# A change to a kernel

A Trainium2 kernel in Tile. Each change is traced through the code before it is run; then its result is given, and at the end why.

## The inputs

From the reference program:

~~~python
D_MODEL = 2048
BATCH = 1
SEQ = 256
DEPTH = 1
N_MEM = 256
HG_HEADS = 16
HG_KDIM = 128
HG_VDIM = 128
D_HG = HG_HEADS * HG_KDIM
D_HG_V = HG_HEADS * HG_VDIM
M2_HEADS = 32
M2_HEADDIM = 64
D_M2 = M2_HEADS * M2_HEADDIM
M2_GROUPS = 8
M2_DSTATE = 128
M2_CONV = 4
D_XBC = D_M2 + 2 * M2_GROUPS * M2_DSTATE
CHUNK = 64
XA_HEADS = 4
XA_HEADDIM = D_MODEL // XA_HEADS
D_FF = 5632
FFN_CONV = 3
NORM_EPS = 1e-6
M2_NORM_EPS = 1e-5
LB_FLOOR = 1e-30
IN_SPLITS = (D_HG, D_HG, D_HG_V, D_HG_V, D_M2, D_XBC, M2_HEADS, D_MODEL, D_MODEL)
N_IN = D_HG + D_HG + D_HG_V + D_HG_V + D_M2 + D_XBC + M2_HEADS + D_MODEL + D_MODEL
kernel_name = "hybrid_hgrn2_mamba2_gated_xattn_convglu"
_drawn_inputs = setup_inputs
def setup_inputs(seed: int = 0) -> dict:
    key = jax.random.key(seed)
    ks = jax.random.split(key, 32)
    L = DEPTH
    f32 = jnp.float32
    def nrm(k, shape, scale):
        return jax.random.normal(k, shape, f32) * scale
    dt0 = jnp.exp(jax.random.uniform(ks[8], (L, M2_HEADS), f32) * (math.log(0.1) - math.log(0.001))
                  + math.log(0.001))
    return {
        "x": nrm(ks[0], (BATCH, SEQ, D_MODEL), 1.0),
        "mem": nrm(ks[1], (BATCH, N_MEM, D_MODEL), 1.0),
        "mix_norm_g": 1.0 + nrm(ks[2], (L, D_MODEL), 0.02),
        "w_in": nrm(ks[3], (L, D_MODEL, N_IN), D_MODEL ** -0.5),
        "hg_lb_logits": 1.0 + nrm(ks[4], (L, D_HG), 0.3),
        "hg_norm_g": 1.0 + nrm(ks[5], (L, D_HG_V), 0.02),
        "m2_conv_w": nrm(ks[6], (L, M2_CONV, D_XBC), M2_CONV ** -0.5),
        "m2_conv_b": nrm(ks[7], (L, D_XBC), 0.02),
        "m2_dt_bias": dt0 + jnp.log(-jnp.expm1(-dt0)),
        "m2_A_log": jnp.log(jax.random.uniform(ks[9], (L, M2_HEADS), f32, 1.0, 16.0)),
        "m2_D": 1.0 + nrm(ks[10], (L, M2_HEADS), 0.1),
        "m2_norm_g": 1.0 + nrm(ks[11], (L, D_M2), 0.02),
        "w_branch_hg": nrm(ks[12], (L, D_HG_V, D_MODEL), D_HG_V ** -0.5),
        "w_branch_m2": nrm(ks[13], (L, D_M2, D_MODEL), D_M2 ** -0.5),
        "w_out": nrm(ks[14], (L, D_MODEL, D_MODEL), D_MODEL ** -0.5),
        "mem_norm_g": 1.0 + nrm(ks[15], (D_MODEL,), 0.02),
        "xa_norm_g": 1.0 + nrm(ks[16], (L, D_MODEL), 0.02),
        "xa_wq": nrm(ks[17], (L, D_MODEL, D_MODEL), D_MODEL ** -0.5),
        "xa_wkv": nrm(ks[18], (L, D_MODEL, 2 * D_MODEL), D_MODEL ** -0.5),
        "xa_wo": nrm(ks[19], (L, D_MODEL, D_MODEL), D_MODEL ** -0.5),
        "ffn_norm_g": 1.0 + nrm(ks[20], (L, D_MODEL), 0.02),
        "ffn_w_up": nrm(ks[21], (L, D_MODEL, 2 * D_FF), D_MODEL ** -0.5),
        "ffn_conv_w": nrm(ks[22], (L, FFN_CONV, D_FF), FFN_CONV ** -0.5),
        "ffn_conv_b": nrm(ks[23], (L, D_FF), 0.02),
        "ffn_w_down": nrm(ks[24], (L, D_FF, D_MODEL), D_FF ** -0.5),
        "final_norm_g": 1.0 + nrm(ks[25], (D_MODEL,), 0.02),
    }
def setup_inputs(seed=0):
    import zlib
    import numpy as np
    out = dict(_drawn_inputs(seed))
    spreads = {}
    factors = {'hg_norm_g': 5.746,
     'm2_conv_b': 4.096,
     'm2_norm_g': 6.069,
     'mem_norm_g': 8.0,
     'xa_norm_g': 8.0,
     'ffn_norm_g': 4.325,
     'ffn_conv_b': 6.233,
     'final_norm_g': 2.725}
    for name, (base, spread) in spreads.items():
        noise = np.random.default_rng([zlib.crc32(name.encode()), seed]).standard_normal(out[name].shape)
        drawn = base * np.exp(spread * noise) if base else spread * noise
        out[name] = __import__('jax').numpy.asarray(drawn.astype(out[name].dtype))
    for name, factor in factors.items():
        out[name] = (out[name] * factor).astype(out[name].dtype)
    return out
~~~

## The kernel

This version passes the check below. Parts that the changes do not touch are left out, as marked.

~~~python
from contextlib import ExitStack
import numpy as np
import concourse.bass as bass
import concourse.tile as tile
from concourse import mybir
from concourse._compat import with_exitstack
F32 = mybir.dt.float32
F32R = mybir.dt.float32r
I32 = mybir.dt.int32
U8 = mybir.dt.uint8
AF = mybir.ActivationFunctionType
ALU = mybir.AluOpType
AX = mybir.AxisListType
PSUM = bass.MemoryType.PSUM
DRAM = bass.MemoryType.DRAM
P = 128
T = 256
D = 2048
KD = D // P
FF = 5632
KF = FF // P
HEADS = 16
GROUPS = 8
EPS = 1e-6
M2_EPS = 1e-5
LN2 = 0.6931471805599453
LEVELS = (1, 2, 4, 8, 16, 32, 64)
PCOLS = {}
_off = 0
for _n, _w in (("mem_g", KD), ("mix_g", KD), ("xa_g", KD), ("ffn_g", KD),
               ("hg_g", KD), ("m2_g", KD), ("lb", KD), ("m2_cw", 128), ("m2_cb", 32),
               ("m2_d", KD), ("f_cw", KF * 3), ("f_cb", KF), ("dtb", 1), ("alog", 1)):
    PCOLS[_n] = (_off, _w)
    _off += _w
NPAR = _off
SMALL = 5
B = 32
NS = 6
FG = 10
NST = 7
def down_steps(half):
    rest = list(range(NST, KF // 2))
    if half:
        rest = rest[-4:] + rest[:-4]
    steps = []
    for s, ordinary in enumerate((3, 2, 1, 2, 1, 1, 1) if half else (2, 2, 2, 2, 2, 2, 1)):
        steps += [(False, rest.pop(0)) for _ in range(ordinary)] + [(True, s)]
    return steps + [(False, k) for k in rest]
MASKW = SMALL * B
CONSTW = P + T + P + B
@with_exitstack
def hybrid_trunk(ctx, tc, xT, memT, par, cst, msk, w_k0, w_ka, w_va, w_hg, w_hv, w_hog, w_ghg, w_bhg, w_dt,
                 w_z, w_m2, w_gm2, w_bm2, w_out, w_q, w_o, w_ug, w_uv, w_ut, w_dn, fin_g, outT):
    nc = tc.nc
    V, S, G, PE = nc.vector, nc.scalar, nc.gpsimd, nc.tensor
    cp = ctx.enter_context(tc.tile_pool(name="cp", bufs=1))
    dp = ctx.enter_context(tc.tile_pool(name="dp", bufs=1, space=DRAM))
    big = ctx.enter_context(tc.tile_pool(name="big", bufs=1))
    wp = ctx.enter_context(tc.tile_pool(name="wp", bufs=3))
    pj = ctx.enter_context(tc.tile_pool(name="pj", bufs=4, space=PSUM))
    pl = ctx.enter_context(tc.tile_pool(name="pl", bufs=2, space=PSUM))
    pm_ = ctx.enter_context(tc.tile_pool(name="pmisc", bufs=2, space=PSUM))
    pin = []
    def mm(*args, **kwargs):
        ins = PE.matmul(*args, **kwargs)
        if pin:
            tc.keep_in_program_order(ins)
    order = [w_ka[n] for n in range(KD - NS)]
    order += [w_hv[0, i] for i in range(4)] + [w_hog[0, i] for i in range(4)]
    for h in range(1, HEADS, 2):
        order += [w_hg[h - 1 + i // 2, i % 2] for i in range(4)]
        q = h // 4 + 1
        tok = w_ghg[h % 4 // 2] if q == HEADS // 4 else w_hog[q] if h % 4 == 1 else w_hv[q]
        order += [tok[i] for i in range(4)]
    order += [w_dt[0]] + [w_z[0, i] for i in range(4)] + [w_m2[0, i] for i in range(4)]
    for c in range(4):
        order += [w_ghg[c, i] for i in range(4) if c >= 2] + [w_bhg[c, i] for i in range(4)]
    for g in range(1, GROUPS):
        order += [w_z[g // 2, i] for i in range(4) if g % 2 == 0] + [w_m2[g, i] for i in range(4)]
    order += [w[c, i] for w in (w_gm2, w_bm2) for c in range(4) for i in range(4)]
    order += [w_out[n] for n in range(KD)]
    order += [w_q[n] for n in range(KD)]
    order += [w_va[g, i] for g in range(4) for i in range(4)]
    order += [w_o[n] for n in range(KD)]
    order += [w[p, i] for p in range(FG) for w in (w_uv, w_ug) for i in range(4)]
    order += [w_ut[c, i] for c in range(KF - 4 * FG) for i in range(2)]
    order += [w_dn[i, j] for i in range(2) for j in range(KF // 2)]
    sums = {len(order) - KF + KF // 2 * i + j for i in range(2)
            for j, (seven, _) in enumerate(down_steps(i)) if seven}
    AHEAD = 2
    WB = 5
    ready = []
    state = {"issued": 0, "used": 0}
    def halves(w, c, d, table=None):
        raw, cols, parts = w
        half = (cols // 256) * 128
        a, b = (0, half) if c < half else (half, cols)
        if c == a:
            hi = wp.tile([P, 1024], F32R, name="hi", bufs=WB)
            lo = wp.tile([P, 1024], F32R, name="lo", bufs=WB)
            parts.append((a, b, hi, lo))
        _, _, hi, lo = parts[-1]
        if table:
            with tc.tile_critical():
                nc.scalar.preload_act_table_set(table)
                S.copy(out=hi[:, c - a:d - a], in_=raw[:, c:d])
        else:
            S.copy(out=hi[:, c - a:d - a], in_=raw[:, c:d])
        V.tensor_tensor(out=lo[:, c - a:d - a], in0=raw[:, c:d],
                        in1=hi[:, c - a:d - a].bitcast(F32), op=ALU.subtract)
    def fetch(pool=wp, name="raw", bufs=3):
        src = order[state["issued"]]
        state["issued"] += 1
        w = (pool.tile([P, 2048], F32, name=name, bufs=bufs), src.shape[1], [])
        return src, w
    def issue():
        seven = state["issued"] in sums
        src, w = fetch()
        cols = w[1]
        nc.sync.dma_start(out=w[0][:, 0:cols], in_=src)
        if seven:
            ready.append(seven_forms(w[0]))
            return
        half = (cols // 256) * 128
        last = state["issued"] == len(order) - KF // 2 + 2
        halves(w, 0, half, "natural_log_exp_and_others" if last else None)
        halves(w, half, cols)
        ready.append(w[2])
    def seven_forms(raw):
        b11, b22, b12, b21 = [raw[:, 512 * i:512 * (i + 1)] for i in range(4)]
        forms = []
        def both(c, d):
            hi = wp.tile([P, 1024], F32R, name="hi", bufs=WB)
            lo = wp.tile([P, 1024], F32R, name="lo", bufs=WB)
            S.copy(out=hi[:, 0:d - c], in_=raw[:, c:d])
            V.tensor_tensor(out=lo[:, 0:d - c], in0=raw[:, c:d], in1=hi[:, 0:d - c].bitcast(F32),
                            op=ALU.subtract)
            forms.extend((hi[:, i:i + 512], lo[:, i:i + 512]) for i in range(0, d - c, 512))
# ... lines 139 to 148 left out
    def step():
        pin.append(True)
        for gen in list(background):
            if next(gen, False) is False:
                background.remove(gen)
        pin.pop()
    def drain():
        while background:
            step()
    def pause(n):
        for _ in range(n):
            yield True
    def prefetch(ahead):
        while state["issued"] < min(state["used"] + ahead, len(order)):
            issue()
    def weights():
        step()
        prefetch(1 + AHEAD)
        state["used"] += 1
        parts = ready.pop(0)
        return parts if state["used"] - 1 in sums else viewer(parts)
    def viewer(parts):
        def view(j, width):
            for a, b, hi, lo in parts:
                if a <= j * width < b:
                    o = j * width - a
                    return hi[:, o:o + width], lo[:, o:o + width]
        return view
    def hl_run(ps, parts, first, last, low_first=False):
        n = len(parts) - 1
        if low_first:
            for i, (_, wl, hl) in enumerate(parts):
                mm(ps[:, 0:T], lhsT=wl, rhs=hl[:, 0:T], start=first and i == 0, stop=False,
                   skip_group_check=True)
            for i, (wh, _, hl) in enumerate(parts):
                mm(ps, lhsT=wh, rhs=hl, start=False, stop=last and i == n, skip_group_check=True)
            return
        for i, (wh, _, hl) in enumerate(parts):
            mm(ps, lhsT=wh, rhs=hl, start=first and i == 0, stop=False)
        for i, (_, wl, hl) in enumerate(parts):
            mm(ps[:, 0:T], lhsT=wl, rhs=hl[:, 0:T], start=False, stop=last and i == n)
    def mm_run(ps, w, items, first, last, low_first=False):
        hl_run(ps, [(*w(j, P), hl) for j, hl in items], first, last, low_first)
    def project(hl):
        w = weights()
        ps = pj.tile([P, 512], F32, name="proj")
        mm_run(ps, w, [(k, hl[:, k, :]) for k in range(KD)], True, True, state["used"] % 2 == 0)
        return ps
    def project_tok(hl):
        ps = [pj.tile([P, 512], F32, name="proj") for _ in range(2)]
# ... lines 199 to 210 left out
    def join(pool, ps, out):
        tmp = pool.tile([P, T], F32, name="jt", bufs=2)
        S.copy(out=tmp, in_=ps[:, T:2 * T])
        V.tensor_tensor(out=out, in0=ps[:, 0:T], in1=tmp, op=ALU.add)
    def join_add(pool, ps, res, out):
        tmp = pool.tile([P, T], F32, name="jt", bufs=2)
        V.tensor_tensor(out=out, in0=ps[:, 0:T], in1=res, op=ALU.add)
        S.copy(out=tmp, in_=ps[:, T:2 * T])
        V.tensor_tensor(out=out, in0=out, in1=tmp, op=ALU.add)
    def split_scaled(dst, src, g):
        S.activation(out=dst[:, 0:T], in_=src, func=AF.Copy, scale=g)
        V.scalar_tensor_tensor(out=dst[:, T:2 * T], in0=src, scalar=g, in1=dst[:, 0:T].bitcast(F32),
                               op0=ALU.mult, op1=ALU.subtract)
    def split(dst, src):
        S.copy(out=dst[..., 0:T], in_=src)
        V.tensor_tensor(out=dst[..., T:2 * T], in0=src, in1=dst[..., 0:T].bitcast(F32), op=ALU.subtract)
    def rsqrt(out, ps, scale, eps_t):
        S.activation(out=out, in_=ps, func=AF.Ln, bias=eps_t, scale=scale)
        S.activation(out=out, in_=out, func=AF.Exp, scale=-0.5)
    def sumsq(pool, acc, src, first):
        if first:
            S.activation(out=acc, in_=src, func=AF.Square)
        else:
            sq = pool.tile([P, T], F32, name="sq", bufs=2)
            S.activation(out=sq, in_=src, func=AF.Square)
            V.tensor_tensor(out=acc, in0=acc, in1=sq, op=ALU.add)
    def row_rsqrt(pool, out, acc):
        ps = pm_.tile([P, 512], F32, name="misc")
        mm(ps[:, 0:T], lhsT=ones, rhs=acc, start=True, stop=True)
        rsqrt(out, ps[:, 0:T], 1.0 / D, eps_t)
    def col_rsqrt(out, acc):
        ps = pm_.tile([P, 512], F32, name="misc")
        for g in range(2):
            mm(ps[:, g:g + 1], lhsT=acc[:, g * P:(g + 1) * P], rhs=ones[:, 0:1],
                      start=True, stop=True)
        rsqrt(out, ps[:, 0:2], 1.0 / D, eps_t)
    def to_squares(yq, n, name):
        yd = dp.tile([n * B, T], F32, name=name, bufs=4)
        for b in range(P // B):
            G.dma_start(out=yd.rearrange("(n i) (b f) -> b i n f", i=B, b=P // B)[b],
                        in_=yq[b * B:(b + 1) * B, :].rearrange("i (n f) -> i n f", n=n))
        return yd
    def turned(pool, y, n, name):
        yq = pool.tile([P, 64 * n], F32, name="yq", bufs=2)
        V.transpose(out=yq, in_=y)
        return to_squares(yq, n, name)
    def in_order(x):
        return x.rearrange("p (b q t) -> p q b t", q=2, t=B)
    def split_in_order(dst, yc):
        hi, lo = [dst[:, o:o + T].rearrange("p (q b t) -> p q b t", q=2, t=B) for o in (0, T)]
        S.copy(out=hi, in_=in_order(yc))
        V.tensor_tensor(out=lo, in0=in_order(yc), in1=hi.bitcast(F32), op=ALU.subtract)
    s1 = big.tile([P, KD, 512], F32R, name="s1")
    s2 = big.tile([P, KD, 512], F32R, name="s2")
    par_t = cp.tile([P, NPAR], F32, name="par_t")
    cst_t = cp.tile([P, CONSTW], F32, name="cst_t")
    msk_t = cp.tile([P, MASKW], U8, name="msk_t")
    ones = cp.tile([P, P], F32, name="ones")
    both_eps = cp.tile([P, 2], F32, name="eps_t")
# ... lines 270 to 273 left out
    def pc(name, i=0, n=1):
        o, _ = PCOLS[name]
        return par_t[:, o + i:o + i + n]
# ... lines 277 to 280 left out
    kT_d = dp.tile([P, 8, T], F32, name="kT_d")
    h2_d = dp.tile([KD, P, T], F32, name="h2_d")
    rows_d = dp.tile([T, D], F32, name="rows_d")
    cum_d = dp.tile([32, T], F32, name="cum_d")
    r_mc = cp.tile([P, 2], F32, name="r_mc")
    with tc.tile_pool(name="st", bufs=1) as st:
        mraw = st.tile([P, KD, T], F32, name="mraw")
        xraw = big.tile([P, KD, T], F32, name="h")
        mski = st.tile([P, MASKW], I32, name="mski")
        macc = st.tile([P, T], F32, name="macc")
        xacc = st.tile([P, T], F32, name="xacc")
        r_mb = st.tile([P, T], F32, name="r_mb")
        r_xb = st.tile([P, T], F32, name="r_xb")
        nc.scalar.dma_start(out=par_t[:, 0:7 * KD], in_=par[:, 0:7 * KD])
        nc.scalar.preload_act_table_set("natural_log_exp_and_others")
        wps = pm_.tile([P, 512], F32, name="misc")
        for _ in range(8):
            mm(wps[:, 0:P], lhsT=ones, rhs=ones, start=True, stop=True)
        pss = [pj.tile([P, 512], F32, name="proj") for _ in range(4)] \
            + [pl.tile([P, 512], F32, name="lev") for _ in range(NS - 4)]
        W = NS * P
        def first_block(k, raw):
            split_scaled(s1[:, k, :], mraw[:, k, :], pc("mem_g", k))
            hi = wp.tile([P, 1024], F32R, name="hi", bufs=WB)
            lo = wp.tile([P, 1024], F32R, name="lo", bufs=WB)
            for c, d in ((0, W // 2), (W // 2, W)) if k < 2 else ((0, W),):
                S.copy(out=hi[:, c:d], in_=raw[:, c:d])
                V.tensor_tensor(out=lo[:, c:d], in0=raw[:, c:d], in1=hi[:, c:d].bitcast(F32),
                                op=ALU.subtract)
            sumsq(st, macc, mraw[:, k, :], k == 0)
            return hi, lo
        def column(n, k):
            c = slice(n * P, (n + 1) * P)
            return parts[k][0][:, c], parts[k][1][:, c], s1[:, k, :]
        parts = {}
        for kk in range(KD // 2):
            raw = st.tile([P, 2 * W], F32, name="raw0", bufs=4)
            if kk == 0:
                for k in range(2):
                    nc.sync.dma_start(out=mraw[:, k, :], in_=memT[:, k, :])
                    nc.sync.dma_start(out=raw[:, k * W:(k + 1) * W],
                                      in_=w_k0[kk, :, k * W:(k + 1) * W])
            else:
                nc.sync.dma_start(out=mraw[:, 2 * kk:2 * kk + 2, :], in_=memT[:, 2 * kk:2 * kk + 2, :])
                nc.sync.dma_start(out=raw, in_=w_k0[kk])
            for i in range(2):
                k = 2 * kk + i
                parts[k] = first_block(k, raw[:, i * W:(i + 1) * W])
                if k < KD - 4:
                    cols = [column(n, k) for n in range(NS)]
                    for n, (wh, _, hl) in enumerate(cols):
                        mm(pss[n], lhsT=wh, rhs=hl, start=k == 0, stop=False)
                    for n, (_, wl, hl) in enumerate(cols):
                        mm(pss[n][:, 0:T], lhsT=wl, rhs=hl[:, 0:T], start=False, stop=False)
        for n in range(NS):
            hl_run(pss[n], [column(n, k) for k in range(KD - 4, KD)], False, True)
        prefetch(AHEAD)
        def normed(r):
            for k in range(KD):
                u = st.tile([P, T], F32, name="u", bufs=2)
                V.scalar_tensor_tensor(out=u, in0=xraw[:, k, :], scalar=pc("mix_g", k),
                                       in1=r, op0=ALU.mult, op1=ALU.mult)
                split(s2[:, k, :], u)
                if k % 4 == 3 and k < KD - 1:
                    yield True
        keys = {}
        for n in range(KD):
            if n >= 8 and n % 4 == 0:
                y = st.tile([P, 1024], F32, name="raw0", bufs=4)
                for q, ps in enumerate(project_tok(s1)):
                    S.activation(out=y.rearrange("p (n q c) -> p q n c", q=2, c=B)[:, q],
                                 in_=ps.rearrange("p (n c) -> p n c", c=B), func=AF.Copy,
                                 scale=r_mc[:, q:q + 1])
                yq = st.tile([P, 1024], F32, name="raw0", bufs=4)
                V.transpose(out=yq, in_=y)
                keys[n // 4] = to_squares(yq, 16, "k_d")
            elif n < 8:
                ps = pss[n] if n < len(pss) else project(s1)
            if n == 0:
                row_rsqrt(st, r_mb, macc)
# ... lines 361 to 374 left out
            if n < 8:
                kt = st.tile([P, T], F32, name="kt", bufs=2)
# ... lines 377 to 380 left out
        lb = st.tile([P, 4, KD], F32, name="lb")
# ... lines 382 to 386 left out
        qsc = cp.tile([P, KD], F32, name="qsc")
# ... lines 388 to 392 left out
        lnl = cp.tile([P, KD], F32, name="lnl")
        nlnl = cp.tile([P, KD], F32, name="nlnl")
        V.tensor_scalar(out=lnl, in0=lb[:, 3], scalar1=-60.0 * LN2, scalar2=None, op0=ALU.add)
        V.tensor_scalar(out=nlnl, in0=lnl, scalar1=-1.0, scalar2=None, op0=ALU.mult)
    pm = big.tile([P, 2, D], F32, name="h")
    mx = ctx.enter_context(ExitStack())
    mp = mx.enter_context(tc.tile_pool(name="mp", bufs=1))
    ab = [mp.tile([P, 3 * P], F32, name=f"a{i}") for i in range(2)]
    for a in ab:
        G.memset(a, 0.0)
    def softplus_neg_abs(x, w, absolute=False):
        if not absolute:
            S.activation(out=w, in_=x, func=AF.Abs)
            x = w
        S.activation(out=w, in_=x, func=AF.Exp, scale=-1.0)
        S.activation(out=w, in_=w, func=AF.Ln, bias=1.0)
    def free(t, off, dims):
        return bass.AP(t.tensor, t.offset + off, [list(t.ap[0])] + [list(d) for d in dims])
    def hg_values():
        ps = project_tok(s2)
        v = mp.tile([P, 2, 512], F32, name="vc", bufs=2)
        for g in range(2):
            S.copy(out=v[:, g, :], in_=ps[g])
        return v
    def hg_gates():
        ps = project_tok(s2)
        w = mp.tile([P, 2, 512], F32, name="sz", bufs=2)
        sg = mp.tile([P, 2, 512], F32, name="sg", bufs=2)
        for g in range(2):
            S.activation(out=w[:, g, :], in_=ps[g], func=AF.Abs)
            S.activation(out=sg[:, g, :], in_=ps[g], func=AF.Relu, scale=-1.0)
        softplus_neg_abs(w, w, absolute=True)
        V.tensor_tensor(out=sg, in0=sg, in1=w, op=ALU.add)
        S.activation(out=sg, in_=sg, func=AF.Exp, scale=-1.0)
        return sg
    def hg_project(h):
        ps = project(s2)
        kq = mp.tile([P, 2, T], F32, name="kq", bufs=2)
        tmp = mp.tile([P, T], F32, name="jt", bufs=2)
        S.activation(out=tmp, in_=ps[:, T:2 * T], func=AF.Copy, scale=qsc[:, h:h + 1])
        V.scalar_tensor_tensor(out=kq[:, 1, :], in0=ps[:, 0:T], scalar=qsc[:, h:h + 1], in1=tmp,
                               op0=ALU.mult, op1=ALU.add)
        ps = project(s2)
        zz = mp.tile([P, 1, T], F32, name="sz", bufs=2)
        join(mp, ps, zz[:, 0, :])
        return kq, zz
    def split_turned(dst, yc, g):
        y = mp.tile([P, T], F32, name="jt", bufs=2)
        S.activation(out=y.rearrange("p (g b t) -> p g b t", b=P // B, g=2),
                     in_=yc.rearrange("p (b g t) -> p g b t", b=P // B, g=2), func=AF.Copy, scale=g)
        split(dst, y)
    def hg_scan(h, kq, zz, v, sg):
        hv = slice((h % 4) * P, (h % 4 + 1) * P)
        yield from pause(2 * (h % 2))
        w = mp.tile([P, 2, T], F32, name="w", bufs=1)
# ... lines 448 to 450 left out
        lf = mp.tile([P, T], F32, name="lf", bufs=1)
# ... lines 452 to 455 left out
        bb = mp.tile([P, 2, T], F32, name="bb", bufs=1)
# ... lines 457 to 459 left out
        t = mp.tile([P, T], F32, name="t", bufs=1)
# ... lines 461 to 463 left out
        ql = mp.tile([P, T // B, B + B // 2], F32, name="ql", bufs=1)
# ... lines 465 to 467 left out
        e = [mp.tile([P, 3, T], F32, name=f"e{j}", bufs=1) for j in range(2)]
        lev = {hw: e[i // 3][:, i % 3, :] for i, hw in enumerate(LEVELS[1:])}
        for j in range(2):
            for hw in LEVELS[1 + 3 * j:4 + 3 * j]:
# ... lines 472 to 477 left out
        ec = mp.tile([P, T], F32, name="ec", bufs=1)
# ... lines 479 to 491 left out
        lp = pl.tile([P, 512], F32, name="lev")
        ep = pl.tile([P, 512], F32, name="lev")
# ... lines 494 to 507 left out
        for g in range(2):
            for blk in range(P // B):
                t0 = g * P + blk * B
                mm(lp[blk * B:(blk + 1) * B, g * W1:(g + 1) * W1], lhsT=kq[:, 0, t0:t0 + B],
                          rhs=ql[:, t0 // B, :], start=True, stop=True)
            for i, hw in enumerate(LEVELS[1:SMALL]):
                o = 2 * W1 + (2 * i + g) * B
                for blk in range(P // B):
# ... lines 516 to 519 left out
        sm = mp.tile([P, 2, B], F32, name="sm", bufs=1)
# ... lines 521 to 539 left out
        ps = pm_.tile([P, 512], F32, name="misc")
# ... lines 541 to 543 left out
        y = mp.tile([P, T], F32, name="lf", bufs=1)
# ... lines 545 to 548 left out
        r = mp.tile([P, 4], F32, name="rt", bufs=2)
# ... lines 550 to 555 left out
        yc = mp.tile([P, T], F32, name="yc", bufs=2)
# ... lines 557 to 559 left out
    yh = big.tile([P, KD, 512], F32R, name="s1")
    vs, sgs = [hg_values()], [hg_gates()]
    for h in range(HEADS):
        background.append(hg_scan(h, *hg_project(h), vs[h // 4], sgs[h // 4]))
        if h % 2 and h // 4 + 1 == HEADS // 4:
            c = h % 4 // 2
            for g, ps in enumerate(project_tok(s2)):
                S.copy(out=pm[:, g, c * 512:(c + 1) * 512], in_=ps)
        elif h % 4 == 1:
# ... lines 569 to 571 left out
    dt_tok = mp.tile([P, 2, 32, 2], F32, name="dt_tok", bufs=1)
    cum_tok = mp.tile([P, 2, 32], F32, name="cum_tok", bufs=1)
    def m2_dt():
        ps = project(s2)
        rows = mp.tile([P, 2, T], F32, name="bb", bufs=1)
        raw, cum = rows[:, 0, :], rows[:, 1, :]
# ... lines 578 to 580 left out
        w = mp.tile([P, T], F32, name="lf", bufs=1)
# ... lines 582 to 584 left out
        an = mp.tile([P, 1], F32, name="an", bufs=1)
# ... lines 586 to 588 left out
        one = mp.tile([P, T], F32, name="jt", bufs=2)
        V.memset(one[0:32], 1.0)
        V.tensor_tensor_scan(out=cum[0:32], data0=one[0:32], data1=w[0:32], initial=0.0,
                             op0=ALU.mult, op1=ALU.add)
        nc.sync.dma_start(out=cum_d, in_=cum[0:32])
        background.append(m2_dt_rows(raw, cum))
    def m2_dt_rows(raw, cum):
        yield from pause(2)
        ps = pm_.tile([P, 512], F32, name="misc")
        for g in range(2):
            for o, x in ((0, raw), (64, cum)):
                ins = PE.transpose(ps[:, o + 32 * g:o + 32 * g + 32], x[0:32, g * P:(g + 1) * P],
                                   eye[0:32, 0:32])
                tc.keep_in_program_order(ins)
        V.tensor_copy(out=dt_tok, in_=free(ps, 0, [(32, 2), (1, 32), (0, 2)]))
        V.tensor_copy(out=cum_tok, in_=ps[:, 64:128].rearrange("p (g h) -> p g h", g=2))
    def m2_chunk(g, i):
        return 2 * g + i if i < 2 else (16 + g if i == 2 else 24 + g)
    def m2_gates():
        zt = mp.tile([P, 2, 512], F32, name="sg", bufs=2)
        for q, ps in enumerate(project_tok(s2)):
            S.copy(out=zt[:, q, :], in_=ps)
        return zt
    def m2_project(g):
        sz = mp.tile([P, 4, T], F32, name="sz", bufs=2)
        cb = mp.tile([P, 4, T], F32, name="vc", bufs=2)
        nc.sync.dma_start(out=cb, in_=cum_d[4 * g:4 * g + 4, :].partition_broadcast(P))
        for i in range(4):
            c = m2_chunk(g, i)
            ps = project(s2)
            raw = mp.tile([P, T], F32, name="t", bufs=1)
            join(mp, ps, raw)
# ... lines 621 to 628 left out
    def m2_scan(g, sz, cb, zt):
        yield from pause(1 + 2 * (g % 2) if g else 0)
        xc = mp.tile([P, 2 * T], F32, name=("w", "ql")[g % 2], bufs=1)
        xv = xc.rearrange("p (m i t) -> p i m t", i=2, t=B)
# ... lines 633 to 642 left out
        x = mp.tile([P, 2, T], F32, name="kq", bufs=2)
        G.dma_start(out=x, in_=yd.rearrange("(q p) c -> p q c", p=P))
        yield from pause(2)
        lm = [mp.tile([P, 2, 3 * P], F32, name=f"e{j}", bufs=1) for j in range(2)]
# ... lines 647 to 657 left out
        ps = pm_.tile([P, 512], F32, name="misc")
# ... lines 659 to 668 left out
        xd = mp.tile([P, 2, T], F32, name="bb", bufs=1)
# ... lines 670 to 674 left out
        yp = pm_.tile([P, 512], F32, name="misc")
# ... lines 676 to 682 left out
        y = mp.tile([P, 2 * T], F32, name="kq", bufs=2)
# ... lines 684 to 689 left out
        yt = mp.tile([P, 2, T], F32, name="bb", bufs=1)
        G.dma_start(out=yt, in_=yd.rearrange("(q p) c -> p q c", p=P))
        yield from pause(4 if g + 1 < GROUPS else 3)
        y = mp.tile([P, 2 * T], F32, name="kq", bufs=2)
        r = mp.tile([P, 4], F32, name="rt", bufs=2)
# ... lines 695 to 708 left out
        yc = mp.tile([P, 2, T], F32, name="yc", bufs=2)
        G.dma_start(out=yc, in_=yd.rearrange("(i p) t -> p i t", p=P))
        yield from pause(4 if g + 1 < GROUPS else 3)
        for i in range(2):
            dst, gn = ym[:, 2 * g + i, :], pc("m2_g", 2 * g + i)
# ... lines 714 to 721 left out
    def gate(name="sz"):
        ps = project_tok(s2)
        sg = mp.tile([P, 2, 512], F32, name=name, bufs=2)
        for g in range(2):
            S.activation(out=sg[:, g, :], in_=ps[g], func=AF.Sigmoid)
        return sg
# ... lines 728 to 730 left out
    for c in range(4):
        o = pm[:, :, c * 512:(c + 1) * 512]
        if c < 2:
            sg = o
            tc.keep_in_program_order(S.activation(out=o, in_=o, func=AF.Sigmoid))
        else:
            sg = gate()
        if c == 3:
# ... lines 739 to 742 left out
    ym = big.tile([P, KD, 512], F32R, name="s1")
# ... lines 744 to 747 left out
    def turn(c):
        for j in range(2):
            tp = pl.tile([P, 512], F32, name="lev")
            for i in range(2):
                for g in range(2):
                    n = 4 * c + 2 * j + i
                    ins = PE.transpose(tp[:, i * T + g * P:i * T + (g + 1) * P],
                                       pm[:, g, n * P:(n + 1) * P], eye)
                    tc.keep_in_program_order(ins)
            split(mg[:, 4 * c + 2 * j:4 * c + 2 * j + 2, :], tp.rearrange("p (n t) -> p n t", n=2))
    def turn_later(c, steps):
        yield from pause(steps)
        turn(c)
    def turn_off(c, y):
        ycs = []
        for j in range(2):
            yd = turned(mp, y[:, 2 * T * j:2 * T * (j + 1)], T // B, "x_d")
            yc = mp.tile([P, 2, T], F32, name="yc", bufs=2)
            G.dma_start(out=yc, in_=yd.rearrange("(i p) t -> p i t", p=P))
            ycs.append(yc)
        yield from pause(3)
        for j in range(2):
            for i in range(2):
                split_in_order(mg[:, 4 * c + 2 * j + i, :], ycs[j][:, i, :])
    sgs = [gate("sg" if c >= 2 else "sz") for c in range(4)]
    mg = big.tile([P, KD, 512], F32R, name="s2")
    for c in range(4):
        ps = project_tok(ym)
        sg = sgs[c]
        y = mp.tile([P, 4 * T], F32, name="vc", bufs=2)
        for g in range(2):
            V.tensor_tensor(out=sg[:, g, :], in0=ps[g], in1=sg[:, g, :], op=ALU.mult)
            o = pm[:, g, c * 512:(c + 1) * 512]
            if c == 3:
                V.tensor_tensor(out=o, in0=o, in1=sg[:, g, :], op=ALU.add)
            else:
                V.tensor_tensor(out=y.rearrange("p (n q c) -> p q n c", q=2, c=B)[:, g],
                                in0=o.rearrange("p (n c) -> p n c", c=B),
# ... lines 786 to 792 left out
    ap = xp.enter_context(tc.tile_pool(name="ap", bufs=1))
    h1 = big.tile([P, KD, T], F32, name="h")
    u2 = big.tile([P, KD, 512], F32R, name="s1")
    acc = ap.tile([P, T], F32, name="acc", bufs=1)
    pss = [pj.tile([P, 512], F32, name="proj") for _ in range(4)]
# ... lines 798 to 803 left out
    for n in range(KD):
        if n % 2 == 0:
            xr = ap.tile([P, 2, T], F32, name="xr", bufs=2)
            nc.sync.dma_start(out=xr, in_=xT[:, n:n + 2, :])
        ps = pss[n] if n < 4 else project(mg)
        join_add(ap, ps, xr[:, n % 2, :], h1[:, n, :])
        split_scaled(u2[:, n, :], h1[:, n, :], pc("xa_g", n))
        sumsq(ap, acc, h1[:, n, :], n == 0)
    r_qc = ap.tile([P, 2], F32, name="r_qc")
    col_rsqrt(r_qc, acc)
    qs_c = ap.tile([P, 2], F32, name="qs_c")
    V.tensor_scalar(out=qs_c, in0=r_qc, scalar1=512.0 ** -0.5, scalar2=None, op0=ALU.mult)
    m2s = big.tile([P, KD, 512], F32R, name="s2")
    pTs, pcs = [], []
    def attend(h, qT, kT):
        yield True
        y = ap.tile([P, 2 * T], F32, name="py", bufs=1)
        yv = y.rearrange("p (n q c) -> p q n c", q=2, c=B)
        for g in range(2):
            ps = pm_.tile([P, 512], F32, name="misc")
            hl_run(ps, [(qT[:, c, g * P:(g + 1) * P], qT[:, c, T + g * P:T + (g + 1) * P],
                         kT[:, c, :]) for c in range(4)], True, True)
            pr = ap.tile([P, T], F32, name="pr", bufs=2)
            join(ap, ps, pr)
            mxv = ap.tile([P, 4], F32, name="mxv", bufs=2)
# ... lines 829 to 837 left out
        yc = ap.tile([P, 2, T], F32, name="pc", bufs=4)
        G.dma_start(out=yc, in_=yd.rearrange("(m p) t -> p m t", p=P))
        pcs.append(yc)
    def weights_of(h):
        pT = pTs[0][:, h % 2 * 2:h % 2 * 2 + 2, :]
        for m in range(2):
            split_in_order(pT[:, m, :], pcs[h][:, m, :])
        pTs.append(pT)
    def first_weights():
        yield from pause(2)
        pTs.append(ap.tile([P, 4, 512], F32R, name="qT", bufs=1))
        weights_of(0)
    def weigh(h, v):
        for c in range(4):
            cs = slice(c * P, (c + 1) * P)
            ps = pm_.tile([P, 512], F32, name="misc")
            hl_run(ps, [(v[:, 2 * m, cs], v[:, 2 * m + 1, cs], pTs[h + 1][:, m, :]) for m in range(2)],
                   True, True)
            o = ap.tile([P, T], F32, name="o", bufs=2)
# ... lines 857 to 862 left out
    for h in range(4):
        kr = ap.tile([P, 4, T], F32, name="kr", bufs=1)
        kT = ap.tile([P, 4, 512], F32R, name="kH", bufs=2)
        if h < 2:
            nc.sync.dma_start(out=kr, in_=kT_d[:, 4 * h:4 * h + 4, :])
            S.copy(out=kT[:, :, 0:T], in_=kr)
            V.tensor_tensor(out=kT[:, :, T:2 * T], in0=kr, in1=kT[:, :, 0:T].bitcast(F32),
                            op=ALU.subtract)
        else:
            nc.sync.dma_start(out=kr, in_=keys[h].rearrange("(c p) t -> p c t", p=P))
            for c in range(4):
                split_in_order(kT[:, c, :], kr[:, c, :])
        qT = ap.tile([P, 4, 512], F32R, name="qT", bufs=1)
        for c in range(4):
            k = 4 * h + c
            if c % 2 == 0:
                mr = ap.tile([P, 2, T], F32, name="xr", bufs=2)
                nc.sync.dma_start(out=mr, in_=memT[:, k:k + 2, :])
            ps = project(u2)
            q = ap.tile([P, T], F32, name="o", bufs=2)
# ... lines 883 to 886 left out
    oh = big.tile([P, KD, 512], F32R, name="s1")
    background.append(first_weights())
    for h in range(4):
        ps = project_tok(m2s)
        v = ap.tile([P, 4, 512], F32R, name="kH", bufs=2)
# ... lines 892 to 898 left out
    u3 = big.tile([P, KD, 512], F32R, name="s2")
    acc = ap.tile([P, T], F32, name="acc", bufs=1)
    def residual(n):
        ht = ap.tile([P, T], F32, name="o", bufs=2)
        V.transpose(out=ht, in_=h1[:, n, :])
        nc.sync.dma_start(out=h2_d[n], in_=ht)
        split_scaled(u3[:, n, :], h1[:, n, :], pc("ffn_g", n))
        sumsq(ap, acc, h1[:, n, :], n == 0)
    def added(p, yc):
        yield from pause(4)
        for i in range(4):
            hv = h1[:, 4 * p + i, :].rearrange("p (q b t) -> p q b t", q=2, t=B)
            V.tensor_tensor(out=hv, in0=in_order(yc[:, i, :]), in1=hv, op=ALU.add)
            residual(4 * p + i)
            yield True
    for p in range(2):
        yq = ap.tile([P, 1024], F32, name="kr", bufs=1)
        for q, ps in enumerate(project_tok(oh)):
            V.transpose(out=yq.rearrange("p (n q r) -> p q n r", q=2, r=B)[:, q],
                        in_=ps.rearrange("p (n c) -> p n c", c=B))
        yd = to_squares(yq, 16, "o_d")
        yc = ap.tile([P, 4, T], F32, name="kH", bufs=2)
# ... lines 921 to 927 left out
    r_f = cp.tile([P, T], F32, name="r_f")
    row_rsqrt(ap, r_f, acc)
    xp.close()
    fp = ctx.enter_context(tc.tile_pool(name="fp", bufs=1))
    ha = fp.tile([P, KF - 24, 512], F32R, name="ha")
    hb = big.tile([P, 8, 512], F32R, name="h")
    hc = big.tile([P, KD, 512], F32R, name="s1")
    hid = [ha[:, i, :] for i in range(KF - 24)] + [hc[:, i, :] for i in range(KD)] \
        + [hb[:, i, :] for i in range(8)]
    fx = ctx.enter_context(ExitStack())
    fu = fx.enter_context(tc.tile_pool(name="fu", bufs=1))
    h2_sq = h2_d.rearrange("n (b i) t -> i (n b) t", i=B)
    def rows_out(name):
        yq = fu.tile([P, 1024], F32, name="yq", bufs=1)
        for q, ps in enumerate(project_tok(u3)):
            V.transpose(out=yq.rearrange("p (n q r) -> p q n r", q=2, r=B)[:, q],
                        in_=ps.rearrange("p (n c) -> p n c", c=B))
        return to_squares(yq, 16, name)
    def token_order(x):
        return x.rearrange("p (q b t) -> p q b t", q=2, t=B)
    def gated(c, g):
        gc = fu.tile([P, T], F32, name="gc", bufs=2)
        S.activation(out=gc, in_=g, func=AF.Identity, bias=pc("f_cb", c), scale=pc("f_cw", 3 * c + 2))
        for s in range(1, 3):
            V.scalar_tensor_tensor(out=gc[:, s:T], in0=g[:, 0:T - s],
                                   scalar=pc("f_cw", 3 * c + 2 - s), in1=gc[:, s:T],
                                   op0=ALU.mult, op1=ALU.add)
        S.activation(out=gc, in_=gc, func=AF.Gelu)
        V.tensor_tensor(out=gc, in0=gc, in1=r_f, op=ALU.mult)
        return gc
    def four(p, vd, gd):
        yield True
        vts, gts = [], []
        for j in range(2):
            for name, d, ts in (("gt", gd, gts), ("vt", vd, vts)):
                t = fu.tile([P, 2, T], F32, name=name, bufs=2)
                G.dma_start(out=t, in_=d[j * T:(j + 1) * T, :].rearrange("(i p) t -> p i t", p=P))
                ts.append(t)
        yield from pause(3)
        for i in range(4):
            c = 4 * p + i
            g = fu.tile([P, T], F32, name="g", bufs=1)
            V.tensor_tensor(out=token_order(g), in0=in_order(gts[i // 2][:, i % 2, :]),
                            in1=token_order(r_f), op=ALU.mult)
            gc = gated(c, g)
            V.tensor_tensor(out=token_order(gc), in0=token_order(gc),
                            in1=in_order(vts[i // 2][:, i % 2, :]), op=ALU.mult)
            split(hid[c], gc)
            if i < 3:
                yield True
    def residual_rows(i):
        if 2 <= i < 18:
            b, n = (i - 2) // 2, i % 2 * (D // 2)
            nc.scalar.dma_start(
                out=rows_d[b * B:(b + 1) * B, n:n + D // 2].rearrange("i (n c) -> i n c", c=B),
                in_=h2_sq[:, n // B:n // B + D // 2 // B, b * B:(b + 1) * B])
    for p in range(FG):
        residual_rows(2 * p)
        vd = rows_out("v_d")
        residual_rows(2 * p + 1)
        background.append(four(p, vd, rows_out("g_d")))
    for c in range(4 * FG, KF):
        ps = project(u3)
        g = fu.tile([P, T], F32, name="g", bufs=1)
        join(fu, ps, g)
        V.tensor_tensor(out=g, in0=g, in1=r_f, op=ALU.mult)
        gc = gated(c, g)
        ps = project(u3)
        up = fu.tile([P, T], F32, name="yq", bufs=1)
        join(fu, ps, up)
        V.tensor_tensor(out=gc, in0=gc, in1=up, op=ALU.mult)
        split(hid[c], gc)
    drain()
    fx.close()
    fd = ctx.enter_context(tc.tile_pool(name="fd", bufs=1))
    xs = big.tile([P, NST, 3, 256], F32R, name="s2")
    def inputs(k, g):
        return hid[k][:, g * P:(g + 1) * P], hid[k][:, T + g * P:T + (g + 1) * P]
    def input_forms(s):
        k = 2 * s
        tmp = fd.tile([P, 4, 512], F32, name="c")
        a, d = ha[:, k:k + 2, 0:T], ha[:, k:k + 2, T:2 * T]
        V.tensor_tensor(out=tmp[:, 0:2, 0:T], in0=a.bitcast(F32), in1=d.bitcast(F32), op=ALU.add)
        a11, a21, a12, a22 = [tmp[:, i, j * P:(j + 1) * P] for i in range(2) for j in range(2)]
        y1, x2, x4, y3 = [tmp[:, 2, j * P:(j + 1) * P] for j in range(4)]
        for out, p, q in ((y1, a21, a22), (x2, a11, y1), (x4, a12, x2), (y3, a21, a11)):
            V.tensor_tensor(out=out, in0=p, in1=q, op=ALU.subtract)
        three = tmp[:, 2, 0:3 * P].rearrange("p (j t) -> p j t", j=3)
        S.copy(out=xs[:, s, :, 0:P], in_=three)
        V.tensor_tensor(out=xs[:, s, :, P:2 * P], in0=three, in1=xs[:, s, :, 0:P].bitcast(F32),
                        op=ALU.subtract)
        S.copy(out=ha[:, k, P:T], in_=y3)
        V.tensor_tensor(out=ha[:, k, T + P:2 * T], in0=y3, in1=ha[:, k, P:T].bitcast(F32),
                        op=ALU.subtract)
    def mm_tok(ps, x, w, start=False, stop=False):
        mm(ps, lhsT=x[0], rhs=w[0], start=start, stop=False)
        mm(ps, lhsT=x[0], rhs=w[1], start=False, stop=False)
        mm(ps, lhsT=x[1], rhs=w[0], start=False, stop=stop)
    def last_sums(b, c0, c1):
        return own[c0 // T][:, 0:T] if b == 3 else acc[b]
    rows = outT.rearrange("(g p) c -> p g c", p=P)
    ss = fd.tile([P, 2, 5], F32, name="ss")
    for i in range(2):
        steps = down_steps(i)
        acc = [pj.tile([P, 512], F32, name="proj") for _ in range(4)]
        own = [pl.tile([P, 512], F32, name="lev") for _ in range(2)] \
            + [pm_.tile([P, 512], F32, name="misc") for _ in range(2)]
        if i:
            acc, own = own, acc
        for j, (seven, q) in enumerate(steps):
            if i == 1 and 4 <= j < 8:
                o = first[:, j - 4, :]
                V.tensor_tensor(out=o, in0=o, in1=gr[:, j % 2 * 512:j % 2 * 512 + 512], op=ALU.mult)
            if j == 10 * i:
                gr = fd.tile([P, 1024], F32, name="gr")
                nc.sync.dma_start(out=gr, in_=fin_g[i:i + 1, :].partition_broadcast(P))
            last = i == 1 and j >= len(steps) - 2
            if i == 0:
                for s in range(NST):
                    if j == 3 * s:
                        input_forms(s)
            w = weights()
            if last and j < len(steps) - 1:
                held = w, q
            elif last:
                V.tensor_tensor(out=c[:, 3, :], in0=acc[3], in1=c[:, 3, :], op=ALU.add)
                for b, c0, c1 in ((0, 0, 512), (1, 0, 512), (2, 0, 512), (3, 0, 256), (3, 256, 512)):
                    ps = last_sums(b, c0, c1)
                    for x, p in (held, (w, q)):
                        for k in range(2):
                            wh, wl = x(2 * k + b % 2, 512)
                            mm_tok(ps, inputs(2 * p + k, b // 2), (wh[:, c0:c1], wl[:, c0:c1]),
                                   start=b == 3 and p == held[1] and k == 0, stop=p == q and k == 1)
            elif seven:
                y1, x2, x4 = [(xs[:, q, n, 0:P], xs[:, q, n, P:2 * P]) for n in range(3)]
                a11, y3 = inputs(2 * q, 0), inputs(2 * q, 1)
                a12, a22 = inputs(2 * q + 1, 0), inputs(2 * q + 1, 1)
                one = dict(start=q == 0, stop=q == NST - 1)
                mm_tok(own[0], a11, w[0], **one)
                mm_tok(acc[1], x4, w[1])
                mm_tok(own[3], y3, w[2], **one)
                mm_tok(acc[0], a12, w[3])
                mm_tok(own[2], x2, w[4], **one)
                mm_tok(own[1], y1, w[5], **one)
                mm_tok(acc[2], a22, w[6])
            else:
                for k in range(2):
                    for b in range(4):
                        mm_tok(acc[b], inputs(2 * q + k, b // 2), w(2 * k + b % 2, 512),
                               start=j == 0 and k == 0,
                               stop=j == len(steps) - (3 if i == 1 and b == 3 else 1) and k == 1)
            if seven and q == NST - 1:
                c = fd.tile([P, 4, 512], F32, name="c") if i == 0 else \
                    big.tile([P, 4, 512], F32, name="h")
                S.copy(out=c[:, 0, :], in_=own[0])
                V.tensor_tensor(out=c[:, 2, :], in0=own[2], in1=c[:, 0, :], op=ALU.subtract)
                V.tensor_tensor(out=c[:, 1, :], in0=own[1], in1=c[:, 2, :], op=ALU.add)
                V.tensor_tensor(out=c[:, 2, :], in0=own[3], in1=c[:, 2, :], op=ALU.add)
                V.tensor_tensor(out=c[:, 3, :], in0=own[1], in1=c[:, 2, :], op=ALU.add)
                for b in range(4):
                    hr = fd.tile([P, 512], F32, name="hr", bufs=2)
                    o = 1024 * i + b % 2 * 512
                    nc.sync.dma_start(out=hr, in_=rows_d[b // 2 * P:(b // 2 + 1) * P, o:o + 512])
                    V.tensor_tensor(out=c[:, b, :], in0=c[:, b, :], in1=hr,
                                    op=ALU.subtract if b == 2 else ALU.add)
        if i == 0:
            for b in range(4):
                g, n = b // 2, b % 2
                V.tensor_tensor(out=c[:, b, :], in0=acc[b], in1=c[:, b, :],
                                op=ALU.subtract if b == 2 else ALU.add)
                S.activation(out=acc[b], in_=c[:, b, :], func=AF.Square,
                             accum_out=ss[:, g, n:n + 1])
            first = c
    def then(ins):
        tc.keep_in_program_order(ins)
    two = wp.tile([P, 4, 512], F32, name="raw", bufs=3)
    for b, c0, c1, slot in ((0, 0, 512, 2), (1, 0, 512, 3), (2, 0, 512, 2), (3, 0, 256, 3),
                            (3, 256, 512, 4)):
        g, n = b // 2, b % 2
        o = c[:, b, c0:c1]
        ps = last_sums(b, c0, c1)
        then(V.tensor_tensor(out=o, in0=ps, in1=o, op=ALU.subtract if b == 2 else ALU.add))
        then(S.activation(out=ps, in_=o, func=AF.Square, accum_out=ss[:, g, slot:slot + 1]))
        then(V.tensor_tensor(out=two[:, b, c0:c1], in0=o, in1=gr[:, n * 512 + c0:n * 512 + c1],
                             op=ALU.mult))
        if slot == 3 and g == 0 or slot == 3 and c1 == T:
            r = fd.tile([P, 3], F32, name="r", bufs=2)
            then(V.tensor_reduce(out=r[:, 0:1], in_=ss[:, g, 0:3 + g], axis=AX.X, op=ALU.add))
            then(V.tensor_scalar(out=r[:, 1:2], in0=r[:, 0:1], scalar1=1.0 / D, scalar2=EPS,
                                 op0=ALU.mult, op1=ALU.add))
        if n == 1 and (g == 0 or slot == 4):
            s = r[:, 2:3]
            then(S.activation(out=s, in_=ss[:, g, slot:slot + 1], func=AF.Ln, bias=r[:, 1:2],
                              scale=1.0 / D))
            then(S.activation(out=s, in_=s, func=AF.Exp, scale=-0.5))
            one = first[:, 2 * g:2 * g + 2, :]
            x, y = two[:, 2 * g, :], two[:, 2 * g + 1, :]
            if g == 0:
                then(S.activation(out=one, in_=one, func=AF.Copy, scale=s))
                then(V.tensor_scalar(out=two[:, 0:2, :], in0=two[:, 0:2, :], scalar1=s, scalar2=None,
                                     op0=ALU.mult))
            else:
                then(V.tensor_scalar(out=y, in0=y, scalar1=s, scalar2=None, op0=ALU.mult))
                then(S.activation(out=x, in_=x, func=AF.Copy, scale=s))
                then(V.tensor_scalar(out=one, in0=one, scalar1=s, scalar2=None, op0=ALU.mult))
            nc.sync.dma_start(out=rows[:, g, 1536:2048], in_=y)
            (nc.scalar if g else nc.sync).dma_start(out=rows[:, g, 1024:1536], in_=x)
            nc.sync.dma_start(out=rows[:, g, 0:1024].rearrange("p (n c) -> p n c", n=2), in_=one)
def _cols(w):
    k, n = w.shape
    return np.ascontiguousarray(
        w.reshape(k // P, P, n // P, P).transpose(2, 1, 0, 3)).reshape(n // P, P, k)
def _toks(w):
    k, n = w.shape
    return np.ascontiguousarray(
        w.reshape(4, k // (4 * P), P, n // 512, 512).transpose(3, 0, 2, 1, 4)
    ).reshape(n // 512, 4, P, 2048)
def _vec(v):
    return np.asarray(v).reshape(-1, P).T
def _tokens(x):
    return np.ascontiguousarray(np.asarray(x).reshape(T, KD, P).transpose(2, 1, 0))
def _layout(inp):
# ... lines 1150 to 1153 left out
    swap = np.arange(D).reshape(GROUPS, 2, P // B, B).transpose(0, 2, 1, 3).ravel()
    xs = _cols(cut(10240, 2048)).reshape(GROUPS, 2, P, 2048)
    b = _cols(cut(12288, 1024))[:, None]
    c = _cols(cut(13312, 1024))[:, None]
# ... lines 1158 to 1164 left out
    out[:4] = out[:4].reshape(2, 2, P, 2, 1024).transpose(3, 0, 2, 1, 4).reshape(4, P, 2048)
    dn = inp["ffn_w_down"][0].reshape(KF // 2, 2, P, 2, 2, 512).transpose(3, 0, 1, 4, 2, 5)
    dn = np.stack([np.stack([dn[i, q][[0, 1, 0, 1], [0, 1, 1, 0]] if seven else
                             dn[i, q].reshape(4, P, 512) for seven, q in down_steps(i)])
                   for i in range(2)])
    par = np.zeros((P, NPAR), f)
    def put(name, a):
        o, w = PCOLS[name]
        par[:a.shape[0], o:o + w] = a
# ... lines 1174 to 1182 left out
    put("m2_d", _vec(np.repeat(inp["m2_D"][0], 64)))
    put("f_cw", inp["ffn_conv_w"][0].T.reshape(KF, P, 3).transpose(1, 0, 2).reshape(P, KF * 3))
    put("f_cb", _vec(inp["ffn_conv_b"][0]))
    put("dtb", inp["m2_dt_bias"][0].reshape(32, 1))
# ... lines 1187 to 1194 left out
    cst[:, P + T + P:] = np.tile(np.eye(B, dtype=f), (P // B, 1))
# ... lines 1196 to 1198 left out
    return {
# ... lines 1200 to 1202 left out
        "w_bhg": _toks(inp["w_branch_hg"][0]), "w_dt": _cols(dt),
        "w_z": _toks(cut(8192, 2048)[:, swap]), "w_m2": np.concatenate([xs, b, c], 1), "w_gm2": _toks(cut(16416, 2048)),
        "w_bm2": _toks(inp["w_branch_m2"][0]), "w_out": out,
        "w_q": _cols(inp["xa_wq"][0]), "w_o": np.concatenate([_toks(inp["xa_wo"][0][:, :1024]).reshape(8, P, D), _cols(inp["xa_wo"][0][:, 1024:])]),
        "w_ug": _toks(up[:, :up_to]), "w_uv": _toks(up[:, FF:FF + up_to]),
        "w_ut": np.stack([_cols(up[:, up_to:FF]), _cols(up[:, FF + up_to:])], 1),
        "w_dn": np.ascontiguousarray(dn.transpose(0, 1, 3, 2, 4)).reshape(2, KF // 2, P, 2048),
        "fin_g": np.asarray(inp["final_norm_g"], f).reshape(2, 1024),
    }
def kernel(**inputs):
# ... lines 1213 to 1217 left out
    for name, a in arrays.items():
        feed[f"in_{name}"] = np.ascontiguousarray(a)
        args.append(nc.dram_tensor(f"in_{name}", a.shape, mybir.dt.from_np(a.dtype),
                                   kind="ExternalInput").ap())
    out = nc.dram_tensor("out", (T, D), F32, kind="ExternalOutput").ap()
# ... lines 1223 to 1227 left out
~~~

## The check

Each version is built for the chip and then run in the instruction-level simulator with its race detector on. The run must end, and the outputs must be finite and agree with the reference within bounds. A version can fail by a data race, a semaphore race, a deadlock, NaN or inf, wrong values, a read of memory that it has not written, or a refusal by the build. The simulator fills memory that was never written with NaN and refuses most reads of bytes that still belong to an earlier tile. Tile gives a tile its slot at its first write; tiles of one tag take their slots in the order in which the code first writes them, while other ready work may be reordered; a deadlock over slots is found when the kernel is built.

## Change 1, to the kernel above

~~~diff
--- before.py
+++ after.py
@@ -37,13 +37,13 @@
 B = 32
 NS = 6
 FG = 10
-NST = 7
+NST = 7, 9
 def down_steps(half):
-    rest = list(range(NST, KF // 2))
+    rest = list(range(NST[half], KF // 2))
     if half:
         rest = rest[-4:] + rest[:-4]
     steps = []
-    for s, ordinary in enumerate((3, 2, 1, 2, 1, 1, 1) if half else (2, 2, 2, 2, 2, 2, 1)):
+    for s, ordinary in enumerate((3, 1, 1, 1, 1, 1, 1, 0, 0) if half else (2, 2, 2, 2, 2, 2, 1)):
         steps += [(False, rest.pop(0)) for _ in range(ordinary)] + [(True, s)]
     return steps + [(False, k) for k in rest]
 MASKW = SMALL * B
@@ -1000,7 +1000,7 @@
     drain()
     fx.close()
     fd = ctx.enter_context(tc.tile_pool(name="fd", bufs=1))
-    xs = big.tile([P, NST, 3, 256], F32R, name="s2")
+    xs = big.tile([P, NST[1], 3, 256], F32R, name="s2")
     def inputs(k, g):
         return hid[k][:, g * P:(g + 1) * P], hid[k][:, T + g * P:T + (g + 1) * P]
     def input_forms(s):
@@ -1043,8 +1043,8 @@
                 nc.sync.dma_start(out=gr, in_=fin_g[i:i + 1, :].partition_broadcast(P))
             last = i == 1 and j >= len(steps) - 2
             if i == 0:
-                for s in range(NST):
-                    if j == 3 * s:
+                for s in range(NST[1]):
+                    if j == (3 * s if s < NST[0] else 3 * s - 6):
                         input_forms(s)
             w = weights()
             if last and j < len(steps) - 1:
@@ -1062,7 +1062,7 @@
                 y1, x2, x4 = [(xs[:, q, n, 0:P], xs[:, q, n, P:2 * P]) for n in range(3)]
                 a11, y3 = inputs(2 * q, 0), inputs(2 * q, 1)
                 a12, a22 = inputs(2 * q + 1, 0), inputs(2 * q + 1, 1)
-                one = dict(start=q == 0, stop=q == NST - 1)
+                one = dict(start=q == 0, stop=q == NST[i] - 1)
                 mm_tok(own[0], a11, w[0], **one)
                 mm_tok(acc[1], x4, w[1])
                 mm_tok(own[3], y3, w[2], **one)
@@ -1076,7 +1076,7 @@
                         mm_tok(acc[b], inputs(2 * q + k, b // 2), w(2 * k + b % 2, 512),
                                start=j == 0 and k == 0,
                                stop=j == len(steps) - (3 if i == 1 and b == 3 else 1) and k == 1)
-            if seven and q == NST - 1:
+            if seven and q == NST[i] - 1:
                 c = fd.tile([P, 4, 512], F32, name="c") if i == 0 else \
                     big.tile([P, 4, 512], F32, name="h")
                 S.copy(out=c[:, 0, :], in_=own[0])
~~~

### Trace

1. The hunks, in order.
   - `NST = 7, 9` becomes a tuple. `down_steps` takes `NST[half]`, and half 1 gets ordinary counts `(3, 1, 1, 1, 1, 1, 1, 0, 0)`. This alters `sums`, `_layout`'s `dn` packing and the half 1 step sequence.
   - `xs` grows to `[P, 9, 3, 256]`, pool `big`, tag `s2`.
   - `input_forms(s)` now runs for s = 0..8, with s = 7, 8 at j = `3 * s - 6`. It writes `xs[:, s]`, `ha[:, 2s, ...]` and the tag `c` scratch.
   - `stop=q == NST[i] - 1` changes on the `own` banks.
   - The `c` evacuation condition becomes `q == NST[i] - 1`.

2. Step lists, run by hand (O = ordinary, S = seven).
   - Half 0: rest = 7..21 (15 entries), and the ordinary counts sum to 13. The list is O7 O8 S0 O9 O10 S1 O11 O12 S2 O13 O14 S3 O15 O16 S4 O17 O18 S5 O19 S6 O20 O21. That is 22 steps, with S6 at j = 19.
   - Half 1: rest = 9..21 rotated to 18, 19, 20, 21, 9..17 (13 entries), and the counts sum to 9. The list is O18 O19 O20 S0 O21 S1 O9 S2 O10 S3 O11 S4 O12 S5 O13 S6 S7 S8 O14 O15 O16 O17. That is again 22 steps, with S8 at j = 17.
   - Each half covers q = 0..21 once. `w_dn` is reshaped with KF // 2 = 22, which agrees. The printed `_layout` line picks blocks by the same `down_steps(i)`, so packed weights and `sums` agree.

3. Is a seven's input form ready before its use? Half 0 forms: s = 0..6 at j = 0, 3, ..., 18, used at 2, 5, 8, 11, 14, 17, 19. The added s = 7 falls at j = 15 and s = 8 at j = 18, both in half 0. They are used in half 1 at j = 16 and 17. Every `xs[:, q]` for q = 0..8 is written in code before it is read, and the `s` loop runs only when `i == 0`. No unwritten slice is read.

4. Does the in-place write destroy an operand that half 0 still wants? `S.copy(out=ha[:, k, P:T], in_=y3)` replaces the second token group of `hid[14]` (s = 7) and `hid[16]` (s = 8), and the lo part goes likewise. Half 0 treats q = 7 and 8 as ordinary and needs the originals: `inputs(2 * q + k, b // 2)` reads hid[14], hid[15] at j = 0 and hid[16], hid[17] at j = 1. The overwrites are emitted at j = 15 and j = 18, so those matmuls come earlier in code and Tile adds the write-after-read dependency. Half 1 has no ordinary step with q below 9, because its `rest` starts at `NST[1]`. This closes on the step list. Had the forms been emitted at j = 0, values would be wrong.

5. Index range. `ha` has KF - 24 = 20 slices, and s = 8 takes `ha[:, 16:18]`, inside. `hid[i]` for i below 20 is `ha[:, i, :]`, so y3 lands where `inputs(2 * q, 1)` reads it. `hid[17]` is untouched, so a12 and a22 remain.

6. `xs` size: 9 · 3 · 256 · 4 = 27,648 B per partition. Tag `s2` is sized by its largest tile, `[P, KD, 512]`, at 32,768 B. Nothing grows. The slot passes from `u3`, whose last readers are the projections before the down phase.

7. The scratch `c` (pool `fd`, one slot): at j = 15 forms 5 and 7 both take it, and at j = 18 forms 6 and 8 do. Each `tmp` has its last read inside its own call, so the next waits only on finished V and S work. The half 0 result `c` shares this tag and is first written at j = 19, after form 8 at j = 18. Could a form come after `first` holds the slot? The latest is j = 18, so no.

8. Half 1's `c` is `big.tile(..., name="h")`, the slot of `hb`, which holds hid[36..43], that is q = 18..21. In half 1 these are read at j = 0, 1, 2 and 4, while `c` is first written at j = 17. All readers of `hb` precede it, so no cycle over the slot. `c` exists before j = 21, where `c[:, 3, :]` is used.

9. PSUM groups in half 1. `start=j == 0 and k == 0` falls on O18 for all four `acc` banks, before S0 adds to any of them. `own` starts at q = 0 (j = 3) and stops at q = 8 (j = 17). Each `own` bank is a separate tile, so one group's start clears no other group's bits; the Trainium skill's PSUM page says a first matmul clears the whole bank × quadrants. `acc[3]` stops at j = 22 - 3 = 19, which is O15, an ordinary step, so that stop is reached. `own[0]` and `own[1]` are restarted at j = 21 by the `b == 3` branch, after the j = 17 evacuation. In half 0 `own` stops at q = 6 and the evacuation matches.

10. The last two steps. `last` covers j = 20 and 21 and is tested before `seven`. They are O16 and O17, so `x(2 * k + b % 2, 512)` calls a viewer, as needed. Three adjacent sevens at 15..17 do not reach this region.

11. Do adjacent sevens jam `hi`/`lo` (WB = 5) or `raw` (3)? Part of `seven_forms` is left out. Seven forms of 512 need at least four 1024-wide tiles, so S6, S7, S8 want twelve or more while five exist. A later tile waits for the one five earlier. The matmuls that free it need only their own step's forms, and nothing on V or S that they need follows the waiting copy, since `input_forms` belongs to half 0. The earlier mix of a seven, an ordinary and a seven already exceeded five. Four fit in five, so a step's own tiles never wait on themselves if each form is split once; the left-out lines hold that count, and they are unchanged. At the end, `held` keeps two `hi` tiles and O17 two more, four of five. This costs time, not progress.

12. The table preload: `last` in `issue` marks the entry at index len(order) - 21, half 1's j = 1, which is O19. It is not a seven, so the early return does not skip it.

13. Values. In half 1 two more pairs go through the seven-product form. The identity is unchanged: q = 7, 8 use the same `y1, x2, x4, y3` and weight forms. Rounding grows slightly, with operands still split into hi and lo. The sum sets for half 0 stay as before.

14. Weighing: the riskiest new access is the in-place write of `ha[:, 14]` and `ha[:, 16]`, closed by O7 and O8 standing at j = 0, 1 against forms at j = 15, 18. The next is the run of three sevens over five slots, which should only stall. No fault was found, and the remaining doubt lies in unseen slot use and error bounds. The forecast is a pass.

Verdict before the run: it passes the check (chance of passing: 90 in 100).

### Result

The version passed the check. It also gave the right result on a Trainium2 chip.

## Why change 1 passed

A near version deadlocked:

~~~text
DeadlockException: Deadlock detected!
Tile c_19361 (needed by I-19362, InstTensorTensor from kernel.py::1010) is waiting for a slot of tag 'c' (without tag= or offset=, a tile's tag is its name) of pool 'fd' (bufs=1); all of that tag's slots are held by c_19343.
Tile hr_20169 (needed by I-20170, InstDMACopy from kernel.py::1090) is waiting for a slot of tag 'hr' (without tag= or offset=, a tile's tag is its name) of pool 'fd' (bufs=2); all of that tag's slots are held by hr_20163, hr_20166.
[cut]
~~~

From that version to this one:

~~~diff
--- before.py
+++ after.py
@@ -1045,5 +1045,5 @@
             if i == 0:
                 for s in range(NST[1]):
-                    if j == (3 * s if s < NST[0] else 3 * s - 4):
+                    if j == (3 * s if s < NST[0] else 3 * s - 6):
                         input_forms(s)
             w = weights()
~~~

The tightest place is tag `c` of pool `fd`, one slot. `input_forms` takes it as `tmp`; half 0's `c` takes it at S6, j = 19, and `first = c` keeps it for reads in half 1 and the closing loop. Every form must therefore come before that first write; within step 19 the forms are emitted ahead of `c`, so j = 19 is the last step that would do.

`3 * s - 6` puts s = 7 at j = 15 and s = 8 at j = 18, so the last scratch is finished before `c` is first written.

The near version's `3 * s - 4` puts s = 7 at 17 and s = 8 at 20, one step after S6. Its scratch then asks for the slot that `first` holds. The message says this: `c_19361` waits in `fd`, held by `c_19343`. Counted from the hunk headers, line 1010 is the first write of `tmp` in `input_forms`. Form 8 is the only form emitted after half 0's `c`, so the waiting tile is its `tmp` and the holder is that result. Half 1 needs form 8 at j = 17, and later code must read `first` before the slot frees, so nothing can move. The `hr` line is likely a consequence.

The deciding rule is in the section on the check and in the message: tiles of one tag take slots in code order of first write, and one slot serves one live tile. The build finds the cycle.

The trace in hindsight. The forecast was right. Step 7 decided it: it placed forms 5 and 7 at j = 15, forms 6 and 8 at j = 18, and half 0's `c` at j = 19, then asked whether a form could come after `first` holds the slot. Step 14 named the write into `ha` as riskiest and passed over the `c` slot, the place where the near version broke, though step 7 had closed it. Step 11 rested partly on the left-out part of `seven_forms`; the pass settles that three adjacent sevens do not deadlock over `hi` and `lo`, and that the error bounds of step 13 are met. The chip's correct result is a separate run that agrees.

To carry over. When extra calls that use a one-slot scratch tag are scheduled into a loop, compare the last call's step with the step at which a long-lived tile first takes the same tag.
